# Expert-rank matmuls and first-pair row selection in the router, and the final RMS norm with its output stores

A Trainium2 kernel in raw Bass, reviewed for correctness before it was run.

## The reference

~~~python
import math
import jax, jax.numpy as jnp
from jax import lax
import numpy as np
D_MODEL = 1024
BATCH = 1
SEQ = 256
DEPTH = 1
EPS = 1e-5
HYENA_WIDTH = D_MODEL // 2
SHORT_CONV = 3
FILTER_EMB_DIM = 17
FILTER_BANDS = (FILTER_EMB_DIM - 1) // 2
FILTER_HIDDEN = 64
DECAY_TARGET = 1e-2
FAST_DECAY_PCT = 0.3
SLOW_DECAY_PCT = 1.5
ATTN_HEADS = 4
ATTN_HEAD_DIM = 64
ATTN_V_DIM = 2 * ATTN_HEAD_DIM
ATTN_WIDTH = ATTN_HEADS * ATTN_V_DIM
Q_BLOCK = 128
N_BRANCHES = 2
IN_COLS = 3 * HYENA_WIDTH + 3 * ATTN_WIDTH + N_BRANCHES * D_MODEL
N_EXPERTS = 32
TOP_K = 4
D_EXPERT = D_MODEL
SWIGLU_LIMIT = 7.0
SWIGLU_ALPHA = 1.702
EXPERT_BLOCK = 256
kernel_name = "hybrid_hyena_diffattn_moe_adaln"
def rms_norm(x, g):
    xf = x.astype(jnp.float32)
    y = xf * lax.rsqrt(jnp.mean(xf * xf, axis=-1, keepdims=True) + EPS)
    return (y * g.astype(jnp.float32)).astype(x.dtype)
def short_conv(u, w, b):
    L = u.shape[1]
    up = jnp.pad(u, ((0, 0), (1, 1), (0, 0)))
    return up[:, :L] * w[0] + up[:, 1:L + 1] * w[1] + up[:, 2:] * w[2] + b
def implicit_filters(L, w1, b1, w2, b2, w3, b3, w4, freq):
    f32 = jnp.float32
    t = jnp.linspace(0.0, 1.0, L, dtype=f32)[:, None]
    w = 2.0 * math.pi * jnp.arange(L, dtype=f32)[:, None] / L
    fr = jnp.linspace(1e-4, FILTER_BANDS - 1, FILTER_BANDS, dtype=f32)[None, :]
    z = jnp.concatenate([t, jnp.cos(fr * w), -jnp.sin(fr * w)], axis=-1)
    fq = freq.astype(f32)
    h = jnp.sin(fq * (z @ w1.astype(f32) + b1.astype(f32)))
    h = jnp.sin(fq * (h @ w2.astype(f32) + b2.astype(f32)))
    h = jnp.sin(fq * (h @ w3.astype(f32) + b3.astype(f32)))
    k = h @ w4.astype(f32)
    min_decay = math.log(DECAY_TARGET) / SLOW_DECAY_PCT
    max_decay = math.log(DECAY_TARGET) / FAST_DECAY_PCT
    deltas = jnp.linspace(min_decay, max_decay, HYENA_WIDTH, dtype=f32)
    decay = jnp.exp(-t * jnp.abs(deltas))
    k = k.reshape(L, 2, HYENA_WIDTH) * decay[:, None, :]
    return k[:, 0], k[:, 1]
def two_sided_long_conv(v, k_fwd, k_bwd):
    B, L, C = v.shape
    k_full = jnp.concatenate([k_fwd, jnp.zeros((1, C), jnp.float32), k_bwd[1:][::-1]], axis=0)
    kf = jnp.fft.rfft(k_full, n=2 * L, axis=0)
    vf = jnp.fft.rfft(v.astype(jnp.float32), n=2 * L, axis=1)
    y = jnp.fft.irfft(vf * kf[None], n=2 * L, axis=1)[:, :L]
    return y.astype(v.dtype)
def hyena_branch(u3, conv_w, conv_b, k_fwd, k_bwd, d_skip):
    uc = short_conv(u3, conv_w, conv_b)
    x0, x1, v = jnp.split(uc, 3, axis=-1)
    v = v * x1
    y = two_sided_long_conv(v, k_fwd, k_bwd) + v * d_skip
    return y * x0
def diff_attention(q, k, v, lam, lam_init, subln_g):
    B, L = q.shape[0], q.shape[1]
    nb = L // Q_BLOCK
    scale = 1.0 / math.sqrt(ATTN_HEAD_DIM)
    slopes = 2.0 ** (-8.0 * jnp.arange(1, ATTN_HEADS + 1, dtype=jnp.float32) / ATTN_HEADS)
    pos = jnp.arange(L, dtype=jnp.float32)
    kf = k.astype(jnp.float32)
    vf = v.astype(jnp.float32)
    qb = q.astype(jnp.float32).reshape(B, nb, Q_BLOCK, ATTN_HEADS, 2, ATTN_HEAD_DIM).transpose(1, 0, 2, 3, 4, 5)
    qpos = pos.reshape(nb, Q_BLOCK)
    def block(args):
        q_blk, q_pos = args
        s = jnp.einsum('bqhcd,bkhcd->bhcqk', q_blk, kf) * scale
        dist = jnp.abs(q_pos[:, None] - pos[None, :])
        s = s - slopes[None, :, None, None, None] * dist[None, None, None]
        p = jax.nn.softmax(s, axis=-1)
        a = p[:, :, 0] - lam * p[:, :, 1]
        return jnp.einsum('bhqk,bkhe->bqhe', a, vf)
    out = lax.map(block, (qb, qpos))
    out = out.transpose(1, 0, 2, 3, 4).reshape(B, L, ATTN_HEADS, ATTN_V_DIM)
    out = rms_norm(out, subln_g) * (1.0 - lam_init)
    return out.reshape(B, L, ATTN_WIDTH).astype(q.dtype)
def moe_ffn(h, w_router, b_router, w_gate_up, b_gate_up, w_down, b_down):
    B, L, D = h.shape
    T = B * L
    hf = h.reshape(T, D)
    logits = (hf @ w_router + b_router).astype(jnp.float32)
    top_val, top_idx = lax.top_k(logits, TOP_K)
    gates = jax.nn.softmax(top_val, axis=-1)
    P = T * TOP_K
    flat_e = top_idx.reshape(P)
    order = jnp.argsort(flat_e)
    e_sorted = flat_e[order]
    tok_sorted = (order // TOP_K).astype(jnp.int32)
    w_sorted = gates.reshape(P)[order]
    counts = jnp.zeros((N_EXPERTS,), jnp.int32).at[flat_e].add(1)
    padded = ((counts + EXPERT_BLOCK - 1) // EXPERT_BLOCK) * EXPERT_BLOCK
    pad_end = jnp.cumsum(padded)
    pad_start = pad_end - padded
    raw_start = jnp.cumsum(counts) - counts
    rank = jnp.arange(P, dtype=jnp.int32) - raw_start[e_sorted]
    dest = pad_start[e_sorted] + rank
    n_blocks = -(-P // EXPERT_BLOCK) + N_EXPERTS
    n_rows = n_blocks * EXPERT_BLOCK
    row_tok = jnp.zeros((n_rows,), jnp.int32).at[dest].set(tok_sorted)
    row_w = jnp.zeros((n_rows,), jnp.float32).at[dest].set(w_sorted)
    block_start = jnp.arange(n_blocks, dtype=jnp.int32) * EXPERT_BLOCK
    block_expert = jnp.minimum(jnp.searchsorted(pad_end, block_start, side='right'), N_EXPERTS - 1)
    def expert_block(args):
        toks, wts, e = args
        xb = hf[toks]
        gu = xb @ w_gate_up[e] + b_gate_up[e]
        gate, up = gu[:, :D_EXPERT], gu[:, D_EXPERT:]
        gate = jnp.minimum(gate, SWIGLU_LIMIT)
        up = jnp.clip(up, -SWIGLU_LIMIT, SWIGLU_LIMIT)
        glu = gate * jax.nn.sigmoid(SWIGLU_ALPHA * gate)
        y = ((up + 1.0) * glu) @ w_down[e] + b_down[e]
        return y * wts[:, None].astype(y.dtype)
    ys = lax.map(expert_block, (row_tok.reshape(n_blocks, EXPERT_BLOCK),
                                row_w.reshape(n_blocks, EXPERT_BLOCK), block_expert))
    out = jnp.zeros((T, D), h.dtype).at[row_tok].add(ys.reshape(n_rows, D).astype(h.dtype))
    return out.reshape(B, L, D)
def setup_inputs(seed: int = 0) -> dict:
    key = jax.random.key(seed)
    ks = jax.random.split(key, 32)
    f32 = jnp.float32
    D, HW, E, DE, FH = D_MODEL, HYENA_WIDTH, N_EXPERTS, D_EXPERT, FILTER_HIDDEN
    n = lambda k, shape, s: (jax.random.normal(k, shape, f32) * s)
    return {
        "x": n(ks[0], (BATCH, SEQ, D), 1.0),
        "c": n(ks[1], (BATCH, D), 1.0),
        "w_ada": n(ks[2], (DEPTH, D, 6 * D), 0.5 * D ** -0.5),
        "b_ada": n(ks[3], (DEPTH, 6 * D), 0.02),
        "norm_mix_g": 1.0 + n(ks[4], (DEPTH, D), 0.02),
        "w_in": n(ks[5], (DEPTH, D, IN_COLS), D ** -0.5),
        "b_in": n(ks[6], (DEPTH, IN_COLS), 0.02),
        "hy_conv_w": n(ks[7], (DEPTH, SHORT_CONV, 3 * HW), SHORT_CONV ** -0.5),
        "hy_conv_b": n(ks[8], (DEPTH, 3 * HW), 0.02),
        "filt_w1": n(ks[9], (DEPTH, FILTER_EMB_DIM, FH), FILTER_EMB_DIM ** -0.5),
        "filt_b1": n(ks[10], (DEPTH, FH), 0.02),
        "filt_w2": n(ks[11], (DEPTH, FH, FH), FH ** -0.5),
        "filt_b2": n(ks[12], (DEPTH, FH), 0.02),
        "filt_w3": n(ks[13], (DEPTH, FH, FH), FH ** -0.5),
        "filt_b3": n(ks[14], (DEPTH, FH), 0.02),
        "filt_w4": n(ks[15], (DEPTH, FH, 2 * HW), 0.2 * FH ** -0.5),
        "filt_freq": 1.0 + n(ks[16], (DEPTH, FH), 0.02),
        "hy_d_skip": n(ks[17], (DEPTH, HW), 1.0),
        "lambda_qk": n(ks[18], (DEPTH, 4, ATTN_HEAD_DIM), 0.1),
        "attn_subln_g": 1.0 + n(ks[19], (DEPTH, ATTN_V_DIM), 0.02),
        "w_hy_out": n(ks[20], (DEPTH, HW, D), HW ** -0.5),
        "w_attn_out": n(ks[21], (DEPTH, ATTN_WIDTH, D), ATTN_WIDTH ** -0.5),
        "w_mix_out": n(ks[22], (DEPTH, D, D), D ** -0.5),
        "norm_ffn_g": 1.0 + n(ks[23], (DEPTH, D), 0.02),
        "w_router": n(ks[24], (DEPTH, D, E), D ** -0.5),
        "b_router": n(ks[25], (DEPTH, E), 0.01),
        "w_gate_up": n(ks[26], (DEPTH, E, D, 2 * DE), D ** -0.5),
        "b_gate_up": n(ks[27], (DEPTH, E, 2 * DE), 0.01),
        "w_down": n(ks[28], (DEPTH, E, DE, D), DE ** -0.5),
        "b_down": n(ks[29], (DEPTH, E, D), 0.01),
        "final_norm_g": 1.0 + n(ks[30], (D,), 0.02),
    }
def reference(x, c, w_ada, b_ada, norm_mix_g, w_in, b_in, hy_conv_w, hy_conv_b,
              filt_w1, filt_b1, filt_w2, filt_b2, filt_w3, filt_b3, filt_w4, filt_freq,
              hy_d_skip, lambda_qk, attn_subln_g, w_hy_out, w_attn_out, w_mix_out,
              norm_ffn_g, w_router, b_router, w_gate_up, b_gate_up, w_down, b_down,
              final_norm_g):
    B, L, D = x.shape
    split_idx = [3 * HYENA_WIDTH, 3 * HYENA_WIDTH + ATTN_WIDTH,
                 3 * HYENA_WIDTH + 2 * ATTN_WIDTH, 3 * HYENA_WIDTH + 3 * ATTN_WIDTH]
    for l in range(DEPTH):
        lam_init = 0.8 - 0.6 * math.exp(-0.3 * l)
        mod = jax.nn.silu(c) @ w_ada[l] + b_ada[l]
        shift1, scale1, gate1, shift2, scale2, gate2 = jnp.split(mod[:, None, :], 6, axis=-1)
        h = rms_norm(x, norm_mix_g[l]) * (1.0 + scale1) + shift1
        u = h @ w_in[l] + b_in[l]
        u_hy, q, k, v, g = jnp.split(u, split_idx, axis=-1)
        k_fwd, k_bwd = implicit_filters(L, filt_w1[l], filt_b1[l], filt_w2[l], filt_b2[l],
                                        filt_w3[l], filt_b3[l], filt_w4[l], filt_freq[l])
        y_hy = hyena_branch(u_hy, hy_conv_w[l], hy_conv_b[l], k_fwd, k_bwd, hy_d_skip[l])
        lq = lambda_qk[l].astype(jnp.float32)
        lam = jnp.exp(jnp.sum(lq[0] * lq[1])) - jnp.exp(jnp.sum(lq[2] * lq[3])) + lam_init
        q = q.reshape(B, L, ATTN_HEADS, 2, ATTN_HEAD_DIM)
        k = k.reshape(B, L, ATTN_HEADS, 2, ATTN_HEAD_DIM)
        v = v.reshape(B, L, ATTN_HEADS, ATTN_V_DIM)
        y_at = diff_attention(q, k, v, lam, lam_init, attn_subln_g[l])
        gts = jax.nn.sigmoid(g.reshape(B, L, N_BRANCHES, D))
        merged = gts[:, :, 0] * (y_hy @ w_hy_out[l]) + gts[:, :, 1] * (y_at @ w_attn_out[l])
        x = x + gate1 * (merged @ w_mix_out[l])
        h = rms_norm(x, norm_ffn_g[l]) * (1.0 + scale2) + shift2
        x = x + gate2 * moe_ffn(h, w_router[l], b_router[l], w_gate_up[l], b_gate_up[l],
                                w_down[l], b_down[l])
    return rms_norm(x, final_norm_g)
_drawn_inputs = setup_inputs
def setup_inputs(seed=0):
    import zlib
    import numpy as np
    out = dict(_drawn_inputs(seed))
    spreads = {}
    factors = {'norm_mix_g': 4.453,
     'b_in': 3.666,
     'hy_conv_b': 4.988,
     'filt_b1': 6.622,
     'filt_b2': 8.0,
     'filt_b3': 6.251,
     'filt_freq': 6.417,
     'attn_subln_g': 178.699,
     'norm_ffn_g': 29.92,
     'b_router': 35.92,
     'b_gate_up': 183.743,
     'b_down': 200.0,
     'final_norm_g': 21.405,
     'lambda_qk': 4.197}
    for name, (base, spread) in spreads.items():
        noise = np.random.default_rng([zlib.crc32(name.encode()), seed]).standard_normal(out[name].shape)
        drawn = base * np.exp(spread * noise) if base else spread * noise
        out[name] = __import__('jax').numpy.asarray(drawn.astype(out[name].dtype))
    for name, factor in factors.items():
        out[name] = (out[name] * factor).astype(out[name].dtype)
    return out
~~~

## The kernel before

This version passed the check below.

Parts that the change does not touch are left out, as marked.

~~~python
import math
from contextlib import ExitStack
import concourse.bass as bass
from concourse import mybir
F32 = mybir.dt.float32
I32 = mybir.dt.int32
U32 = mybir.dt.uint32
ALU = mybir.AluOpType
ACT = mybir.ActivationFunctionType
AX = mybir.AxisListType
P = 128
D = 1024
L = 256
TT = L // P
KD = D // P
HW = 512
CT = HW // P
HEADS = 4
E = 32
TOPK = 4
FE = 1024
SLOTS = 64
ITEMS = 48
EXTRA = ITEMS - E
EPS = 1e-5
LAM_INIT = 0.2
SLOPES = [2.0 ** (-8.0 * (h + 1) / HEADS) for h in range(HEADS)]
TWO_PI = 2.0 * math.pi
TAB = {}
# ... lines 30 to 34 left out
TABW = _at
TAB1 = TAB["tri"][0]
C_C, C_BHY, C_BQ, C_BK, C_BG, C_W, C_CB, C_DS, C_SG, C_F, C_BA, C_GM, C_ROW = \
    0, 8, 20, 24, 28, 44, 80, 92, 96, 97, 101, 117, 125
PACKED = ("c", "hy_conv_w", "hy_conv_b", "hy_d_skip", "attn_subln_g", "norm_mix_g", "filt_b1", "filt_b2", "filt_b3",
          "filt_freq", "t_z", "filt_w1", "filt_w2", "filt_w3")
FILT = (("z", L), ("w1", 64), ("w2", 64), ("w3", 64))
# ... lines 42 to 102 left out
def build(nc, a, out):
    with ExitStack() as ctx:
# ... lines 105 to 117 left out
        arena = ctx.enter_context(nc.sbuf_tensor("arena", [P, top[0]], F32))
        table_i = ctx.enter_context(nc.sbuf_tensor("table_i", [1, 64], I32))
        ps = ctx.enter_context(nc.psum_tensor("ps", [P, 8, 512], F32))
# ... lines 121 to 128 left out
        def span(name, off, words):
            o = regions[name][0] + off
            return arena[:, o:o + words]
        ident, tri, iota, ones, lane = tab("ident"), tab("tri"), tab("iota"), tab("ones"), tab("lane32")
        dist = tab("dist").rearrange("p (q k) -> p q k", q=TT)
        ring = [at("ring", 4096 * s, 4096) for s in range(6)]
        NJ, NC = 4, 2
# ... lines 136 to 142 left out
        Y = at("ur", 0, 2048).rearrange("p (f c) -> p f c", f=4)
# ... lines 144 to 171 left out
        lam_rows = at("g2b", 0, 256)
        wr = at("lam").rearrange("p (k e) -> p k e", k=KD)
        wr_scaled = at("cs").rearrange("p (k e) -> p k e", k=KD)
        modc = at("modc").rearrange("p (g q j) -> p g q j", g=3, q=4)
        gate1B, gate2B = at("g1b"), at("g2b")
        gs2 = lambda k: modc[:, 2, k // 4, k % 4:k % 4 + 1]
        sh2 = lambda k: modc[:, 1, 2 + k // 4, k % 4:k % 4 + 1]
        x1 = at("xn").rearrange("p (t d) -> p t d", t=TT)
        sel_bias = at("gub")
        ada_total = span("g1b", 0, 2048)
        tiny_at = [0]
        def tiny(words):
            o = tiny_at[0]
            tiny_at[0] += words
            return at("tiny", o, words)
        ss, rs, ss4 = tiny(2), tiny(2), tiny(4)
        lamcol, lam2, negm, sums, rinv, rlam = tiny(1), tiny(2), tiny(4), tiny(4), tiny(4), tiny(2)
        oss, ors, nwt = tiny(4), tiny(4), tiny(8)
        log = tiny(64).rearrange("p (t e) -> p t e", t=TT)
        oh_words = tiny(256)
        oh = oh_words.rearrange("p (k t e) -> p k t e", k=TOPK, t=TT)
        wrk = tiny(64).rearrange("p (t e) -> p t e", t=TT)
        top8 = tiny(16).rearrange("p (t k) -> p t k", t=TT)
        where8 = tiny(16).rearrange("p (t k) -> p t k", t=TT)
        which = tiny(8).rearrange("p (k t) -> p k t", k=TOPK)
        gexp = tiny(8).rearrange("p (k t) -> p k t", k=TOPK)
        gsum, gden = tiny(2), tiny(2)
        gk = tiny(8).rearrange("p (k t) -> p k t", k=TOPK)
        pk = tiny(8).rearrange("p (k t) -> p k t", k=TOPK)
        M = tiny(64).rearrange("p (t e) -> p t e", t=TT)
        G = tiny(64).rearrange("p (t e) -> p t e", t=TT)
        nov, exc, inc, tmpe = tiny(32), tiny(48), tiny(32), tiny(32)
        cntT = at("g1b", 384, 128)
        ef = tiny(ITEMS)
        ohI = tiny(ITEMS + 2)
        pairs_f = tiny(3)
        cmpI = at("g1b", 512, 512).rearrange("p (i e) -> p i e", i=EXTRA)
        pos_k = at("g1b", 0, 256).rearrange("p (k t e) -> p k t e", k=TOPK, t=TT)
        rank = tiny(64).rearrange("p (t e) -> p t e", t=TT)
        wrk2 = tiny(64).rearrange("p (t e) -> p t e", t=TT)
        cntT2 = at("cs", 0, 128)
        mrs = tiny(4).rearrange("p (t e) -> p t e", t=TT)
        M01, rank01 = tiny(4).rearrange("p (t e) -> p t e", t=TT), tiny(4).rearrange("p (t e) -> p t e", t=TT)
        mixed_gate, squares = tab("dist"), at("kf", 2024, 512)
        GT = oh_words
        hTp = at("ht", 0, 1024).rearrange("p (k s) -> p k s", k=KD)
        Sel = at("ht", 1024, 256).rearrange("p (t s) -> p t s", t=TT)
        Wt = at("ht", 1280, 256).rearrange("p (t s) -> p t s", t=TT)
        Wtmp = at("ht", 1536, 256).rearrange("p (t s) -> p t s", t=TT)
        Pw = at("ht", 1792, 256).rearrange("p (t q) -> p t q", t=TT)
        actT = tab("dist").rearrange("p (j s) -> p j s", j=4)
        actT2 = at("actT2").rearrange("p (j s) -> p j s", j=4)
        u_sb, s_sb, g_sb = at("kf", 2024, 512), at("g1b", 0, 512), at("g1b", 512, 512)
        t_sb = act_o = u_sb
        mask = at("mask").rearrange("p (i s) -> p i s", i=2)
        fin = at("xn").rearrange("p (t d) -> p t d", t=TT)
        zT = at("sc", 0, 256)
        w1, w2, w3 = at("sc", 256, 64), at("sc", 320, 64), at("sc", 384, 64)
# ... lines 230 to 232 left out
            return prmT[p0:p1, c:c + 1]
        def sem(name):
            return ctx.enter_context(nc.semaphore(name))
        names = """tab_in late_in x_in prm_in filt_in w4_in ada_half in_half decay_in dft_in inv_in ada_in lam_in bv_in br_in wr_in gain_in
            gub_in bd_in fg_in out_done bd_sb
            pad_zero sig_c silu_c
            f1_ps f2_ps f3_ps f4_ps ang_1 ang_2 ang_3 hid_1 hid_2 hid_3 filt_sb
            weighted x_sq xn_rdy xT_ps ada_used ada0_sb ada1_sb ada2_sb mc_ps
            mc_sb h1_sb h1_act kA_ps kN_ps kB_ps kA_sb kf_done
            u_ps u_sb v_sb vT_rdy vt_ps vt_sb V_ps Y_rdy yT_ps yhy_rdy lam_a lam_e
            s_ps s_sb negm_rdy exp_done a_rdy aT_ps aT_sb o_ps o_sq on_rdy oT_ps oT_sb
            rb_ps rb_sb pj_ps pj_sb gat_rdy mix_ps x1_rdy out0_done x1_sq  x1T_ps bc_sb x1T_dve x1T_act exc_sb
            log_ps top_rdy top_exp m_rdy rank_ps cnt_ps cnt_sb ex_ps g_all gt_ps gt_sb tables sel0_rdy m01_rdy ga0_act ga0_dve
            consumed tr_done sc_done ga_done pt_done
            g_rdy sig_rdy act_rdy actT_rdy y_rdy ga_sb pt_sb sel_rdy wt_rdy mask_rdy
            sc_part fin_sq fin_rs fin_act fin_rdy loop_y dve_step act_step dve_loop half_used half_in""".split()
        S = {n: sem(n) for n in names}
        s_front = [sem(f"front_in{j}") for j in range(6)]
        s_slot = [sem(f"slot_in{k}") for k in range(11)]
        s_last = [sem(f"last_down_in{c}") for c in range(4)]
        pj_bank = (0, 1, 4, 5)
        class Steps:
            def __init__(self, eng, s, base=0):
                self.eng, self.s, self.base, self.n = eng, s, base, 0
            def __call__(self, ins):
                ins.then_inc(self.s, 1)
                self.n += 1
                self.eng.wait_ge(self.s, self.base + self.n)
            def start(self, ins):
                ins.then_inc(self.s, 1)
                self.n += 1
# ... lines 264 to 274 left out
        blocks += [("in", j, 0) for j in range(6, 10)] + [("hy", 0, 0), ("att", 0, 0), ("mix", 0, 0), ("mix", 1, 0)]
        where = {b: n for n, b in enumerate(blocks)}
        def front_count(b):
            return 16 * (where[b] // 6 + 1 + (b == ("mix", 1, 0)))
# ... lines 279 to 297 left out
        in8, in9, hy, att, mix0, mix1 = (ring[where[b] % 6] for b in blocks[-6:])
        front_words = lambda b: ring[where[b] % 6] if b[0] in ("ada", "in") else block_view(b)
        slots = [in8, span("dft", 0, 4096), in9, span("kt", 0, 4096), hy, att, span("ur", 4096, 4096), span("ur", 0, 4096),
                 mix0, mix1, span("x", 0, 4096)]
        HALVED = 9
        NS = len(slots)
        A0, DA, B0, DB, PAIR = 0, NJ, NJ + NC, 2 * NJ + NC, 2 * (NJ + NC)
        FIXED = E // 2 - 1
        L_B, L_DA, L_DB = NJ, 2 * NJ, 2 * NJ + NC
# ... lines 307 to 322 left out
        def _(sp):
# ... lines 324 to 406 left out
            def looped_pair(p, e_a, e_b):
                sp.wait_ge(S["loop_y"], p)
                for j in range(NJ):
                    free(p, j)
# ... lines 411 to 423 left out
                return sp.value_load(table_i[0:1, bass.ds(index, 1)], min_val=0, max_val=E - 1)
            first_again, landed, _ = place(0, DB + 1)
            sp.wait_ge(S["half_used"], 1)
            sp.dma_start(first_again[:, 0:2048], w_dn[1, 1][:, 0:2048]).then_inc(S["half_in"], 16)
            free(0, DB + 1)
            sp.dma_start(first_again[:, 2048:4096], w_dn[1, 1][:, 2048:4096]).then_inc(landed, 16)
            for p in range(1, FIXED):
                pair_of(p, 2 * p, 2 * p + 1)
            sp.wait_ge(S["tables"], 2)
            n_pairs = sp.value_load(table_i[0:1, 48:49], min_val=E // 2, max_val=ITEMS // 2)
            with sp.Fori(FIXED, n_pairs) as p:
                looped_pair(p, expert_of(p * 2), expert_of(p * 2 + 1))
            q = sp.value_load(table_i[0:1, 49:50], min_val=E // 2 - 1, max_val=ITEMS // 2 - 1)
            sp.wait_ge(S["consumed"], used(q, NJ))
            sp.dma_start(fgB, a["final_norm_g"][:].partition_broadcast(P)).then_inc(S["fg_in"], 16)
            for n, h in enumerate((1, 0)):
                sp.wait_ge(S["fin_rdy"], n + 1)
                sp.dma_start(out[0, P:2 * P, 512 * h:512 * (h + 1)], fin[:, 1, 512 * h:512 * (h + 1)])\
                    .then_inc(S["out_done"], 16)
            sp.wait_ge(S["out0_done"], 16 * 2)
            sp.wait_ge(S["out_done"], 16 * 2)
        @block.gpsimd
        def _(pool):
            pool.wait_ge(S["filt_sb"], TT)
            pool.wait_ge(S["kB_ps"], 2)
            nc.gpsimd.memset(uraw[:, :, 0:1], 0.0).then_inc(S["pad_zero"], 1)
            nc.gpsimd.memset(uraw[:, :, 257:258], 0.0).then_inc(S["pad_zero"], 1)
        @block.tensor
        def _(pe):
            mm = pe.matmul
            def bank(b, n=512, o=0):
                return ps[:, b, o:o + n]
            def front_in(b):
                pe.wait_ge(s_front[where[b] % 6], front_count(b))
                return block_view(b)
            pe.wait_ge(S["filt_in"], 16)
            mm(ps[0:64, 0, 0:256], w1[0:17, :], zT[0:17, :], start=True, stop=True).then_inc(S["f1_ps"], 1)
            pe.wait_ge(S["hid_1"], 1)
            mm(ps[0:64, 1, 0:256], w2[0:64, :], hid[0:64, :], start=True, stop=True).then_inc(S["f2_ps"], 1)
            def ada_first(b, j):
                w = block_view(("ada", 0, j))
# ... lines 465 to 475 left out
            def ada_sum(g, b):
                pe.wait_ge(S["weighted"], 4 * g)
                for q in range(4):
                    last = mm(ps[32 * q:32 * q + 32, b, :], ones[:, 0:32], ada_total[:, q * 512:(q + 1) * 512],
                              start=True, stop=True)
                last.then_inc(S["ada_used"], 1)
            def ada_cols(g, b):
# ... lines 483 to 494 left out
            pe.wait_ge(S["hid_2"], 1)
            mm(ps[0:64, 2, 0:256], w3[0:64, :], hid[0:64, :], start=True, stop=True).then_inc(S["f3_ps"], 1)
            ada_first(3, 1)
            pe.wait_ge(S["hid_3"], 1)
            pe.wait_ge(S["w4_in"], 16)
            for t in range(TT):
                for s in range(2):
                    mm(bank(4 + 2 * s + t), hid[0:64, t * P:(t + 1) * P], w4[0:64, s * HW:(s + 1) * HW],
                       start=True, stop=True).then_inc(S["f4_ps"], 1)
            pe.wait_ge(S["tab_in"], 16)
            pe.wait_ge(S["xn_rdy"], 1)
# ... lines 506 to 684 left out
            def mixed(t, c0, n, k):
                w = mix[0][:, k, c0:c0 + n] if k < 4 else mix[1][:, c0 // 512, k - 4, c0 % 512:c0 % 512 + n]
                return mm(bank(7 if c0 == 768 else 2 * t + c0 // 512, n), merged[:, k, t * P:(t + 1) * P], w,
                          start=(k == 0), stop=(k == KD - 1), skip_group_check=True)
            pe.wait_ge(S["pj_sb"], 6)
            for k in range(4):
# ... lines 691 to 730 left out
            residual_turned(1, range(4, KD)).then_inc(S["x1T_ps"], 1)
            router(0, range(4, KD)).then_inc(S["log_ps"], 1)
            pe.wait_ge(S["x1T_dve"], 2)
            router(1, range(4))
            pe.wait_ge(S["x1T_act"], 2)
            router(1, range(4, KD)).then_inc(S["log_ps"], 1)
            def add_x1(t, h):
                mm(bank(2 * t + h), ident, x1[:, t, h * 512:(h + 1) * 512], start=True, stop=False, skip_group_check=True)
            def biases(s):
                for h in range(2):
                    for b in range(2):
                        mm(ps[64 * h:64 * h + 64, 4 + b, :], mask[E * b:E * b + E, s, :],
                           sel_bias[E * b:E * b + E, h * 512:(h + 1) * 512], start=True, stop=False)
            def ranks(o, m):
                n = m.shape[2]
                mm(bank(1, n, o), tri, m[:, 0, :], start=True, stop=True)
                mm(bank(1, n, o + n), ones, m[:, 0, :], start=True, stop=False)
                return mm(bank(1, n, o + n), tri, m[:, 1, :], start=False, stop=True)
            pe.wait_ge(S["gub_in"], 32)
            pe.wait_ge(S["mask_rdy"], 1)
            biases(0)
            pe.wait_ge(S["m01_rdy"], 1)
            ranks(0, M01).then_inc(S["rank_ps"], 1)
            def gather0(t, c):
                for k in (2 * c, 2 * c + 1):
                    last = mm(bank(7 - c % 2, 128, (c // 2) * 256 + (k % 2) * 128), xn[:, t, k * P:(k + 1) * P], Sel[:, t, :],
                              start=(t == 0 and k % 2 == 0), stop=(t == 1), skip_group_check=True)
                return last
            def counts():
                pe.wait_ge(S["m_rdy"], 1)
                ranks(64, M)
                mm(bank(1, 32, 192), ones, M[:, 0, :], start=True, stop=False)
                mm(bank(1, 32, 192), ones, M[:, 1, :], start=False, stop=True)
                for t in range(TT):
                    last = mm(ps[0:32, 1, 256:384], M[:, t, :], ones, start=(t == 0), stop=(t == TT - 1))
                last.then_inc(S["cnt_ps"], 1)
            def expert_sums():
                pe.wait_ge(S["cnt_sb"], 2)
                mm(bank(1, 48, 384), cntT2[0:E, :], tri[0:E, 0:48], start=True, stop=True).then_inc(S["ex_ps"], 1)
            def gather(p):
                pe.wait_ge(S["sel_rdy"], p + 1)
# ... lines 772 to 781 left out
            def gate_up_block(p, s, j):
# ... lines 783 to 785 left out
                for kk in range(2):
                    k = 2 * j + kk
                    for b in range(2):
                        for h in range(2):
                            o = kk * 2048 + b * 1024 + h * 512
                            last = mm(ps[64 * h:64 * h + 64, 4 + b, :], hTp[:, k, s * 64:(s + 1) * 64],
                                      w[:, o:o + 512], start=False, stop=(k == KD - 1))
                    if first and kk == 0:
                        last.then_inc(S["half_used"], 1)
                last.then_inc(S["consumed"], 1)
            def gate_up(p, s):
# ... lines 797 to 803 left out
            def down(pieces, act=actT, out_bank=6):
                n = KD // len(pieces)
                for c, (rows, landed, count) in enumerate(pieces):
                    pe.wait_ge(landed, count)
                    for qq in range(n):
# ... lines 809 to 849 left out
            def expert_weights_turned():
                pe.wait_ge(S["g_all"], TOPK)
                for t in range(TT):
                    last = pe.transpose(ps[0:E, 6, 128 * t:128 + 128 * t], G[:, t, :], ident)
# ... lines 854 to 872 left out
            def down_b(p):
# ... lines 874 to 880 left out
                if isinstance(p, int) and p == 0:
                    pe.wait_ge(S["half_in"], 16)
                down([place(p, DB + c) for c in range(NC)])
            pe.wait_ge(S["act_rdy"], 1)
# ... lines 885 to 928 left out
            pe.wait_ge(S["pt_sb"], n_pairs)
            pe.wait_ge(S["loop_y"], n_pairs)
            scattered(0, 0, True).then_inc(S["sc_part"], 1)
            pe.wait_ge(S["y_rdy"], n_pairs * 2)
            for t, h in ((0, 1), (1, 0), (1, 1)):
                scattered(t, h, True).then_inc(S["sc_part"], 1)
        @block.scalar
        def _(act):
            A = nc.scalar.activation
# ... lines 938 to 951 left out
            for t in range(TT):
                A(xn[:, t, :], x[:, t, :], ACT.Square, accum_out=ss[:, t:t + 1]).then_inc(S["x_sq"], 1)
            sine(1)
            sine(2)
# ... lines 956 to 1011 left out
            for j in range(2 * HEADS):
# ... lines 1013 to 1030 left out
                if j in (4, 7):
# ... lines 1032 to 1035 left out
                    A(at("bv"), ps[:, 6 + t, :], ACT.Square).then_inc(S["o_sq"], 1)
            for n, g in enumerate((at("uc", 2048, 1024), at("ur", 2048, 1024))):
                act.wait_ge(S["u_sb"], 16 + 2 * n)
                A(g, g, ACT.Sigmoid).then_inc(S["gat_rdy"], 1)
# ... lines 1040 to 1044 left out
            def row_squares(t, h, ready):
# ... lines 1046 to 1048 left out
                A(squares, x1[:, t, 512 * h:512 * (h + 1)], ACT.Square,
                  accum_out=ss4[:, 2 * t + h:2 * t + h + 1]).then_inc(S["x1_sq"], 1)
            def columns_in(t, half):
                act.wait_ge(S["x1T_ps"], 1 + t + half * t)
# ... lines 1053 to 1060 left out
            for n in range(2):
                act.wait_ge(S["ga_done"], 2 * n + 1)
                for c in range(2):
                    k = 4 * n + c
                    last = A(hTp[:, k, :], ps[:, 7, (2 * n + c) * P:(2 * n + c + 1) * P], ACT.Identity, scale=gs2(k), bias=sh2(k))
                last.then_inc(S["ga0_act"], 1)
            act.wait_ge(S["top_rdy"], 1)
            A(gexp, gexp, ACT.Exp).then_inc(S["top_exp"], 1)
            def sigmoid(i):
                act.wait_ge(S["g_rdy"], i + 1)
                A(s_sb, g_sb, ACT.Sigmoid, scale=1.702).then_inc(S["sig_rdy"], 1)
            def act_copy(i, dst=actT):
                act.wait_ge(S["tr_done"], i + 1)
                A(dst.rearrange("p j s -> p (j s)"), ps[:, 7, :], ACT.Copy).then_inc(S["actT_rdy"], 1)
            def gathered_half(p, half):
                act.wait_ge(S["ga_done"], p * 2 + (half + 3))
                for kk in range(4):
                    k = 4 * half + kk
                    last = A(hTp[:, k, :], ps[:, 7 - half, kk * P:(kk + 1) * P], ACT.Identity,
                             scale=gs2(k), bias=sh2(k))
                last.then_inc(S["ga_sb"], 1)
            def gathered(p):
# ... lines 1083 to 1091 left out
                gathered(p + 1)
                act_copy(p * 2 + 1)
            def looped_pair(p):
                sigmoid(p * 2)
                act_copy(p * 2)
                sigmoid(p * 2 + 1)
                gathered(p + 1)
                act_copy(p * 2 + 1, actT2)
            pair_of(0)
            with act.Fori(1, FIXED) as p:
                pair_of(p)
            act.wait_ge(S["tables"], 2)
            n_pairs = act.value_load(table_i[0:1, 48:49], min_val=E // 2, max_val=ITEMS // 2)
            with act.Fori(FIXED, n_pairs) as p:
                looped_pair(p)
            for t in range(TT):
                for h in range(2):
                    act.wait_ge(S["sc_part"], 2 * t + h + 1)
                    A(junk[:, 512 * (2 * t + h):512 * (2 * t + h + 1)], ps[:, 2 * t + h, :], ACT.Square,
                      accum_out=ss4[:, 2 * t + h:2 * t + h + 1]).then_inc(S["fin_sq"], 1)
            act.wait_ge(S["fin_rs"], 1)
            for h in range(2):
                A(fin[:, 0, 512 * h:512 * (h + 1)], fin[:, 0, 512 * h:512 * (h + 1)], ACT.Copy, scale=rs[:, 0:1])\
                    .then_inc(S["fin_act"], 1)
                act.wait_ge(S["fin_act"], h + 1)
                act.dma_start(out[0, 0:P, 512 * h:512 * (h + 1)], fin[:, 0, 512 * h:512 * (h + 1)])\
                    .then_inc(S["out0_done"], 16)
        @block.vector
        def _(v):
            V = nc.vector
            step = Steps(v, S["dve_step"])
            def rstd1(dst, src, n, done=None):
                m, t = nwt[:, 0:1], nwt[:, 4:5]
                step(V.tensor_scalar(m, src, -0.5 / n, -0.5 * EPS, ALU.mult, ALU.add))
                step(V.tensor_scalar(dst.bitcast(I32), m.bitcast(I32), -0.5, float(0x5F3759DF - 1077936128), ALU.mult, ALU.add))
                for n in range(3):
                    step(V.scalar_tensor_tensor(t, dst, m, dst, ALU.mult, ALU.mult))
                    last = V.scalar_tensor_tensor(dst, t, 1.5, dst, ALU.add, ALU.mult)
                    if n < 2 or done is None:
                        step(last)
                if done is not None:
                    last.then_inc(done, 1)
            def rstd_start(dst, src, n):
                w = dst.shape[1]
                m = nwt[:, 0:w]
                step(V.tensor_scalar(m, src, 1.0 / n, EPS, ALU.mult, ALU.add))
                step(V.tensor_scalar(dst.bitcast(I32), m.bitcast(I32), -0.5, float(0x5F3759DF), ALU.mult, ALU.add))
            def rstd_round(dst, done=None):
                w = dst.shape[1]
                m, t = nwt[:, 0:w], nwt[:, 4:4 + w]
                step(V.scalar_tensor_tensor(t, dst, -0.5, dst, ALU.mult, ALU.mult))
                step(V.tensor_tensor(t, t, m, ALU.mult))
# ... lines 1144 to 1146 left out
                else:
                    last.then_inc(done, 1)
            def rstd(dst, src, n, done=None):
                rstd_start(dst, src, n)
                rstd_round(dst)
                rstd_round(dst)
                rstd_round(dst, done)
            def angle(n, src):
                step(V.tensor_scalar(ang[0:64, :], src, col(C_F + n - 1, 0, 64), col(C_F + 3, 0, 64), ALU.add, ALU.mult))
# ... lines 1156 to 1167 left out
            step(V.tensor_tensor(cb, at("cs", 0, 8), prmT[:, C_C:C_C + 8], ALU.mult))
            sig(v, V.tensor_copy(cs, cb.unsqueeze(2).to_broadcast([P, KD, 32])), "silu_c", 1)
            v.wait_ge(S["x_sq"], TT)
            rstd(rs, ss, D)
            v.wait_ge(S["hid_1"], 1)
            v.wait_ge(S["f2_ps"], 1)
            angle(2, ps[0:64, 1, 0:256])
            step(V.tensor_scalar(xn[:, 0, :], x[:, 0, :], rs[:, 0:1], None, ALU.mult))
            V.tensor_scalar(xn[:, 1, :], x[:, 1, :], rs[:, 1:2], None, ALU.mult).then_inc(S["xn_rdy"], 1)
            v.wait_ge(S["hid_2"], 1)
            v.wait_ge(S["f3_ps"], 1)
# ... lines 1179 to 1307 left out
            def head_scale(t):
                if t:
                    v.wait_ge(S["oT_ps"], t)
                V.tensor_tensor(on.rearrange("p (h e) -> p h e", h=HEADS),
                                ps[:, 6 + t, :].rearrange("p (h e) -> p h e", h=HEADS),
                                ors.unsqueeze(2).to_broadcast([P, HEADS, P]), ALU.mult).then_inc(S["on_rdy"], 1)
            def head_turned(t):
                v.wait_ge(S["oT_ps"], t + 1)
# ... lines 1316 to 1328 left out
            for j in range(1, 2 * HEADS):
# ... lines 1330 to 1335 left out
                if j == 1:
                    gs_cols = at("modc", 32, KD).unsqueeze(2).to_broadcast([P, KD, E])
                    v.wait_ge(S["rb_ps"], 1)
                    v.wait_ge(S["br_in"], 16)
                    sig(v, V.tensor_tensor(at("br"), at("br"), ps[:, 2, 0:E], ALU.add), "rb_sb", 1)
                    sig(v, V.tensor_tensor(wr_scaled, wr, gs_cols, ALU.mult), "rb_sb", 2)
                elif j == 5:
                    head_squares(0)
                    rstd_start(ors, oss, P)
                    rstd_round(ors)
                elif j == 6:
                    rstd_round(ors)
                    rstd_round(ors)
            head_turned(0)
            head_squares(1)
            rstd(ors, oss, P)
            head_scale(1)
            head_turned(1)
# ... lines 1354 to 1362 left out
            def rows_of(p):
                src = ohI[:, bass.ds(p * 2, 2)] if not isinstance(p, int) else ohI[:, 2 * p:2 * p + 2]
                V.tensor_copy(mask, src.unsqueeze(2).to_broadcast([P, 2, SLOTS])).then_inc(S["mask_rdy"], 1)
            def residual(t, c0, n, ready, count):
                v.wait_ge(S["mix_ps"], ready)
# ... lines 1368 to 1380 left out
            columns_in(1, 2)
            residual(1, 768, 256, 5, 5)
            v.wait_ge(S["x1_sq"], 2 * TT)
            row_halves = ss4.rearrange("p (t h) -> p t h", t=TT)
            step(V.tensor_tensor(ss, row_halves[:, :, 0], row_halves[:, :, 1], ALU.add))
            rstd(rs, ss, D)
            for t in range(TT):
                v.wait_ge(S["log_ps"], TT)
                step(V.scalar_tensor_tensor(log[:, t, :], ps[:, 0, E * t:E * t + E], rs[:, t:t + 1], at("br"),
                                            ALU.mult, ALU.add))
            for t in range(TT):
                step(V.max(top8[:, t, :], log[:, t, :]))
            for t in range(TT):
                step(V.max_index(where8[:, t, :].bitcast(U32), top8[:, t, :], log[:, t, :]))
            step(V.tensor_copy(which, where8[:, :, 0:TOPK].rearrange("p t k -> p k t").bitcast(U32)))
            step(V.tensor_tensor(oh, iota[:, 0:E].unsqueeze(1).unsqueeze(1).to_broadcast([P, TOPK, TT, E]),
                                 which.unsqueeze(3).to_broadcast([P, TOPK, TT, E]), ALU.is_equal))
            sig(v, V.tensor_reduce(M01, oh[:, :, :, 0:2].rearrange("p k t e -> p t e k"), AX.X, ALU.add), "m01_rdy", 1)
            step(V.tensor_tensor(mrs, M01, rs.unsqueeze(2).to_broadcast([P, TT, 2]), ALU.mult))
            v.wait_ge(S["rank_ps"], 1)
            step(V.tensor_copy(rank01, ps[:, 1, 0:4].rearrange("p (t e) -> p t e", t=TT)))
            for t in range(TT):
                for e in range(2):
                    last = V.tensor_scalar(Sel[:, t, e * SLOTS:(e + 1) * SLOTS], iota[:, 0:SLOTS],
                                           rank01[:, t, e:e + 1], mrs[:, t, e:e + 1], ALU.is_equal, ALU.mult)
                    if e == 0:
                        step.start(last)
                    else:
                        v.wait_ge(S["dve_step"], step.n)
                        last.then_inc(S["sel_rdy" if t else "sel0_rdy"], 1)
            sig(v, V.tensor_reduce(M, oh.rearrange("p k t e -> p t e k"), AX.X, ALU.add), "m_rdy", 1)
            topv = top8[:, :, 0:TOPK].rearrange("p t k -> p k t")
            sig(v, V.tensor_tensor(gexp, topv, topv[:, 0, :].unsqueeze(1).to_broadcast([P, TOPK, TT]), ALU.subtract),
                "top_rdy", 1)
            def columns_gathered(n):
                v.wait_ge(S["ga_done"], 2 * n + 2)
# ... lines 1417 to 1423 left out
            def blocks_beyond(dst, cnt, tmp, signal=None):
                step(V.tensor_scalar(dst, cnt, 64.0, None, ALU.is_gt))
                for n, edge in enumerate((128.0, 192.0)):
                    step(V.tensor_scalar(tmp, cnt, edge, None, ALU.is_gt))
                    ins = V.tensor_tensor(dst, dst, tmp, ALU.add)
# ... lines 1429 to 1433 left out
            def positions():
                step(V.tensor_tensor(inc, exc[:, 0:E], nov, ALU.add))
                step(V.tensor_tensor(tmpe, exc[:, 0:E], tab("item")[:, 0:E], ALU.subtract))
                step(V.tensor_scalar(tmpe, tmpe, 31.0, None, ALU.add))
                wide = lambda c: c.unsqueeze(1).to_broadcast([P, TT, E])
                step(V.tensor_scalar(wrk, rank, 64.0, None, ALU.is_ge))
                step(V.tensor_tensor(wrk, wrk, wide(tmpe), ALU.mult))
                step(V.tensor_tensor(wrk, wrk, wide(tab("item")[:, 0:E]), ALU.add))
                step(V.scalar_tensor_tensor(wrk2, wrk, 64.0, rank, ALU.mult, ALU.add))
                for k in range(TOPK):
                    step(V.tensor_tensor(pos_k[:, k, :, :], oh[:, k, :, :], wrk2, ALU.mult))
                step(V.tensor_reduce(pk, pos_k, AX.X, ALU.add))
            def activate(i, done, st):
                v.wait_ge(S["consumed"], done)
# ... lines 1448 to 1452 left out
            def select(st):
                for k in range(TOPK):
                    for t in range(TT):
                        s = pk[:, k, t:t + 1]
                        if k == 0:
                            ins = V.tensor_scalar(Sel[:, t, :], iota, s, None, ALU.is_equal)
                        else:
                            ins = V.scalar_tensor_tensor(Sel[:, t, :], iota, s, Sel[:, t, :], ALU.is_equal, ALU.add)
                        st(ins)
                for t in range(TT):
                    ins = V.tensor_scalar(Sel[:, t, :], Sel[:, t, :], rs[:, t:t + 1], None, ALU.mult)
                    if t == TT - 1:
                        ins.then_inc(S["sel_rdy"], 1)
                    else:
                        st(ins)
            def weigh(st):
                for k in range(TOPK):
                    for t in range(TT):
                        dst = Wt if k == 0 else Wtmp
# ... lines 1472 to 1508 left out
            def item_tables():
# ... lines 1510 to 1513 left out
                step(V.memset(ohI[:, ITEMS:ITEMS + 2], 0.0))
                step(V.tensor_scalar(ohI[:, E:ITEMS], ef[:, E:ITEMS], lane, None, ALU.is_equal))
                step(V.tensor_scalar(tmpe[:, 0:8], tab("odd"), exc[:, 40:41], None, ALU.is_le))
                step(V.tensor_reduce(pairs_f[:, 0:1], tmpe[:, 0:8], AX.X, ALU.add))
                step(V.tensor_scalar(pairs_f[:, 0:1], pairs_f[:, 0:1], float(E // 2), None, ALU.add))
                sig(v, V.tensor_copy(table_i[0:1, 0:ITEMS], ef[0:1, :]), "tables", 1)
# ... lines 1520 to 1526 left out
            def pair_of(p, st):
# ... lines 1528 to 1530 left out
                else:
                    y_copy(used(p, 0), 1, 6, "loop_y")
                    activate(p * 2, used(p, DA), st)
                    v.wait_ge(S["pt_done"], p)
# ... lines 1535 to 1539 left out
                if not isinstance(p, int):
                    v.wait_ge(S["sc_done"], p)
                y_copy(used(p, B0), 0, 6, "loop_y" if isinstance(p, int) else None)
                if isinstance(p, int):
                    expert_weights()
# ... lines 1545 to 1548 left out
            def looped_pair(p, st):
# ... lines 1550 to 1560 left out
                placed(p)
                y_copy(used(p, PAIR), 1, 5, "loop_y")
            pair_of(0, step)
            down_bias_scaled()
            PER = 2 * 2 + (TOPK * TT + TOPK - 2) + 1 + (TOPK * TT + 1)
            with v.Fori(1, FIXED) as p:
                st = Steps(v, S["dve_loop"], p * PER - PER)
                pair_of(p, st)
                assert st.n == PER, (st.n, PER)
            y_copy(used(FIXED, 0), 1)
            v.wait_ge(S["tables"], 2)
            n_pairs = v.value_load(table_i[0:1, 48:49], min_val=E // 2, max_val=ITEMS // 2)
            with v.Fori(FIXED, n_pairs) as p:
                st = Steps(v, S["dve_loop"], p * PER - PER)
                looped_pair(p, st)
                assert st.n == PER, (st.n, PER)
            v.wait_ge(S["fg_in"], 16)
            def scaled_by_g(t, h):
                v.wait_ge(S["fin_sq"], 2 * t + h + 1)
                step(V.tensor_tensor(fin[:, t, 512 * h:512 * (h + 1)], ps[:, 2 * t + h, :], fgB[:, 512 * h:512 * (h + 1)],
                                     ALU.mult))
            scaled_by_g(0, 0)
            scaled_by_g(0, 1)
            scaled_by_g(1, 0)
            v.wait_ge(S["fin_sq"], 4)
            halves = ss4.rearrange("p (t h) -> p t h", t=TT)
            step(V.tensor_tensor(ss, halves[:, :, 0], halves[:, :, 1], ALU.add))
            rstd(rs, ss, D, S["fin_rs"])
            v.wait_ge(S["fin_rs"], 1)
            V.scalar_tensor_tensor(fin[:, 1, 512:1024], ps[:, 3, :], rs[:, 1:2], fgB[:, 512:1024], ALU.mult, ALU.mult)\
                .then_inc(S["fin_rdy"], 1)
            V.tensor_scalar(fin[:, 1, 0:512], fin[:, 1, 0:512], rs[:, 1:2], None, ALU.mult).then_inc(S["fin_rdy"], 1)
def kernel(**inputs):
    import numpy as np
    import concourse.bacc as bacc
    from concourse.bass_utils import run_bass_kernel_spmd
    nc = bacc.Bacc("TRN2", target_bir_lowering=False, num_devices=1, dynamic_dma_scratch_size=1024)
    arrays, aps = {}, {}
    given = {name: np.asarray(value) for name, value in list(inputs.items()) + list(host_tables().items())}
    given["t_cols"], given["t_filt"] = columns(given), filter_pack(given)
    for name in PACKED:
        del given[name]
    for name, v in given.items():
# ... lines 1604 to 1615 left out
        aps[name] = nc.dram_tensor("in_" + name, v.shape, mybir.dt.from_np(v.dtype), kind="ExternalInput").ap()
    out = nc.dram_tensor("out_0", (1, L, D), F32, kind="ExternalOutput").ap()
# ... lines 1618 to 1621 left out
~~~

## The change

The change shortens two serial stretches of the kernel. In the router, a two-expert one-hot is built ahead of the full one, the rank computation takes two matmuls instead of three, and the ranks are used straight from PSUM as per-partition scalars. At the end, the reciprocal root mean square comes from a ScalarE `Sqrt`, a VectorE reciprocal and one Newton round, with the mean of the first half row prepared early. The four output stores are redistributed over the SP and Activation queues.

~~~diff
--- before.py
+++ after.py
@@ -183,9 +183,9 @@
         def tiny(words):
             o = tiny_at[0]
             tiny_at[0] += words
             return at("tiny", o, words)
-        ss, rs, ss4 = tiny(2), tiny(2), tiny(4)
+        ss, rs, ss4, fin_pre, root = tiny(2), tiny(2), tiny(4), tiny(2), tiny(2)
         lamcol, lam2, negm, sums, rinv, rlam = tiny(1), tiny(2), tiny(4), tiny(4), tiny(4), tiny(2)
         oss, ors, nwt = tiny(4), tiny(4), tiny(8)
         log = tiny(64).rearrange("p (t e) -> p t e", t=TT)
         oh_words = tiny(256)
@@ -210,9 +210,10 @@
         rank = tiny(64).rearrange("p (t e) -> p t e", t=TT)
         wrk2 = tiny(64).rearrange("p (t e) -> p t e", t=TT)
         cntT2 = at("cs", 0, 128)
         mrs = tiny(4).rearrange("p (t e) -> p t e", t=TT)
-        M01, rank01 = tiny(4).rearrange("p (t e) -> p t e", t=TT), tiny(4).rearrange("p (t e) -> p t e", t=TT)
+        M01 = tiny(4).rearrange("p (t e) -> p t e", t=TT)
+        oh01 = at("g1b", 256, 16).rearrange("p (k t e) -> p k t e", k=TOPK, t=TT)
         mixed_gate, squares = tab("dist"), at("kf", 2024, 512)
         GT = oh_words
         hTp = at("ht", 0, 1024).rearrange("p (k s) -> p k s", k=KD)
         Sel = at("ht", 1024, 256).rearrange("p (t s) -> p t s", t=TT)
@@ -244,9 +245,9 @@
             rb_ps rb_sb pj_ps pj_sb gat_rdy mix_ps x1_rdy out0_done x1_sq  x1T_ps bc_sb x1T_dve x1T_act exc_sb
             log_ps top_rdy top_exp m_rdy rank_ps cnt_ps cnt_sb ex_ps g_all gt_ps gt_sb tables sel0_rdy m01_rdy ga0_act ga0_dve
             consumed tr_done sc_done ga_done pt_done
             g_rdy sig_rdy act_rdy actT_rdy y_rdy ga_sb pt_sb sel_rdy wt_rdy mask_rdy
-            sc_part fin_sq fin_rs fin_act fin_rdy loop_y dve_step act_step dve_loop half_used half_in""".split()
+            sc_part fin_sq fin_pre fin_root fin_rs fin_act fin_rdy loop_y dve_step act_step dve_loop half_used half_in""".split()
         S = {n: sem(n) for n in names}
         s_front = [sem(f"front_in{j}") for j in range(6)]
         s_slot = [sem(f"slot_in{k}") for k in range(11)]
         s_last = [sem(f"last_down_in{c}") for c in range(4)]
@@ -435,14 +436,16 @@
                 looped_pair(p, expert_of(p * 2), expert_of(p * 2 + 1))
             q = sp.value_load(table_i[0:1, 49:50], min_val=E // 2 - 1, max_val=ITEMS // 2 - 1)
             sp.wait_ge(S["consumed"], used(q, NJ))
             sp.dma_start(fgB, a["final_norm_g"][:].partition_broadcast(P)).then_inc(S["fg_in"], 16)
-            for n, h in enumerate((1, 0)):
-                sp.wait_ge(S["fin_rdy"], n + 1)
-                sp.dma_start(out[0, P:2 * P, 512 * h:512 * (h + 1)], fin[:, 1, 512 * h:512 * (h + 1)])\
-                    .then_inc(S["out_done"], 16)
-            sp.wait_ge(S["out0_done"], 16 * 2)
-            sp.wait_ge(S["out_done"], 16 * 2)
+            sp.wait_ge(S["fin_rdy"], 1)
+            sp.dma_start(out[0, P:2 * P, 512:1024], fin[:, 1, 512:1024]).then_inc(S["out_done"], 16)
+            sp.wait_ge(S["fin_act"], 1)
+            sp.dma_start(out[0, 0:P, 0:512], fin[:, 0, 0:512]).then_inc(S["out_done"], 16)
+            sp.wait_ge(S["fin_rdy"], 2)
+            sp.dma_start(out[0, P:2 * P, 0:512], fin[:, 1, 0:512]).then_inc(S["out_done"], 16)
+            sp.wait_ge(S["out0_done"], 16)
+            sp.wait_ge(S["out_done"], 16 * 3)
         @block.gpsimd
         def _(pool):
             pool.wait_ge(S["filt_sb"], TT)
             pool.wait_ge(S["kB_ps"], 2)
@@ -742,11 +745,10 @@
                         mm(ps[64 * h:64 * h + 64, 4 + b, :], mask[E * b:E * b + E, s, :],
                            sel_bias[E * b:E * b + E, h * 512:(h + 1) * 512], start=True, stop=False)
             def ranks(o, m):
                 n = m.shape[2]
-                mm(bank(1, n, o), tri, m[:, 0, :], start=True, stop=True)
-                mm(bank(1, n, o + n), ones, m[:, 0, :], start=True, stop=False)
-                return mm(bank(1, n, o + n), tri, m[:, 1, :], start=False, stop=True)
+                mm(bank(1, 2 * n, o), tri, m.rearrange("p t e -> p (t e)"), start=True, stop=False, skip_group_check=True)
+                return mm(bank(1, n, o + n), ones, m[:, 0, :], start=False, stop=True, skip_group_check=True)
             pe.wait_ge(S["gub_in"], 32)
             pe.wait_ge(S["mask_rdy"], 1)
             biases(0)
             pe.wait_ge(S["m01_rdy"], 1)
@@ -1103,20 +1105,24 @@
             act.wait_ge(S["tables"], 2)
             n_pairs = act.value_load(table_i[0:1, 48:49], min_val=E // 2, max_val=ITEMS // 2)
             with act.Fori(FIXED, n_pairs) as p:
                 looped_pair(p)
+            A(root[:, 0:1], ones[:, 0:1], ACT.Sqrt)
             for t in range(TT):
                 for h in range(2):
                     act.wait_ge(S["sc_part"], 2 * t + h + 1)
                     A(junk[:, 512 * (2 * t + h):512 * (2 * t + h + 1)], ps[:, 2 * t + h, :], ACT.Square,
                       accum_out=ss4[:, 2 * t + h:2 * t + h + 1]).then_inc(S["fin_sq"], 1)
+                act.wait_ge(S["fin_pre"], t + 1)
+                act.wait_ge(S["fin_sq"], 2 * t + 2)
+                A(root[:, t:t + 1], ss4[:, 2 * t + 1:2 * t + 2], ACT.Sqrt, scale=1.0 / D, bias=fin_pre[:, t:t + 1])\
+                    .then_inc(S["fin_root"], 1)
             act.wait_ge(S["fin_rs"], 1)
             for h in range(2):
                 A(fin[:, 0, 512 * h:512 * (h + 1)], fin[:, 0, 512 * h:512 * (h + 1)], ACT.Copy, scale=rs[:, 0:1])\
                     .then_inc(S["fin_act"], 1)
-                act.wait_ge(S["fin_act"], h + 1)
-                act.dma_start(out[0, 0:P, 512 * h:512 * (h + 1)], fin[:, 0, 512 * h:512 * (h + 1)])\
-                    .then_inc(S["out0_done"], 16)
+            act.wait_ge(S["fin_act"], 2)
+            act.dma_start(out[0, 0:P, 512:1024], fin[:, 0, 512:1024]).then_inc(S["out0_done"], 16)
         @block.vector
         def _(v):
             V = nc.vector
             step = Steps(v, S["dve_step"])
@@ -1392,14 +1398,16 @@
                 step(V.max(top8[:, t, :], log[:, t, :]))
             for t in range(TT):
                 step(V.max_index(where8[:, t, :].bitcast(U32), top8[:, t, :], log[:, t, :]))
             step(V.tensor_copy(which, where8[:, :, 0:TOPK].rearrange("p t k -> p k t").bitcast(U32)))
-            step(V.tensor_tensor(oh, iota[:, 0:E].unsqueeze(1).unsqueeze(1).to_broadcast([P, TOPK, TT, E]),
-                                 which.unsqueeze(3).to_broadcast([P, TOPK, TT, E]), ALU.is_equal))
-            sig(v, V.tensor_reduce(M01, oh[:, :, :, 0:2].rearrange("p k t e -> p t e k"), AX.X, ALU.add), "m01_rdy", 1)
+            chosen = lambda dst, n: step(V.tensor_tensor(dst, iota[:, 0:n].unsqueeze(1).unsqueeze(1).to_broadcast([P, TOPK, TT, n]),
+                                                         which.unsqueeze(3).to_broadcast([P, TOPK, TT, n]), ALU.is_equal))
+            chosen(oh01, 2)
+            sig(v, V.tensor_reduce(M01, oh01.rearrange("p k t e -> p t e k"), AX.X, ALU.add), "m01_rdy", 1)
             step(V.tensor_tensor(mrs, M01, rs.unsqueeze(2).to_broadcast([P, TT, 2]), ALU.mult))
+            chosen(oh, E)
             v.wait_ge(S["rank_ps"], 1)
-            step(V.tensor_copy(rank01, ps[:, 1, 0:4].rearrange("p (t e) -> p t e", t=TT)))
+            rank01 = ps[:, 1, 0:4].rearrange("p (t e) -> p t e", t=TT)
             for t in range(TT):
                 for e in range(2):
                     last = V.tensor_scalar(Sel[:, t, e * SLOTS:(e + 1) * SLOTS], iota[:, 0:SLOTS],
                                            rank01[:, t, e:e + 1], mrs[:, t, e:e + 1], ALU.is_equal, ALU.mult)
@@ -1578,15 +1586,21 @@
             def scaled_by_g(t, h):
                 v.wait_ge(S["fin_sq"], 2 * t + h + 1)
                 step(V.tensor_tensor(fin[:, t, 512 * h:512 * (h + 1)], ps[:, 2 * t + h, :], fgB[:, 512 * h:512 * (h + 1)],
                                      ALU.mult))
+            def first_half_mean(t):
+                v.wait_ge(S["fin_sq"], 2 * t + 1)
+                sig(v, V.tensor_scalar(fin_pre[:, t:t + 1], ss4[:, 2 * t:2 * t + 1], 1.0 / D, EPS, ALU.mult, ALU.add), "fin_pre", t + 1)
+            first_half_mean(0)
             scaled_by_g(0, 0)
             scaled_by_g(0, 1)
+            first_half_mean(1)
             scaled_by_g(1, 0)
             v.wait_ge(S["fin_sq"], 4)
-            halves = ss4.rearrange("p (t h) -> p t h", t=TT)
-            step(V.tensor_tensor(ss, halves[:, :, 0], halves[:, :, 1], ALU.add))
-            rstd(rs, ss, D, S["fin_rs"])
+            step(V.scalar_tensor_tensor(nwt[:, 0:2], ss4.rearrange("p (t h) -> p t h", t=TT)[:, :, 1], 1.0 / D, fin_pre, ALU.mult, ALU.add))
+            v.wait_ge(S["fin_root"], 2)
+            step(V.reciprocal(rs, root))
+            rstd_round(rs, S["fin_rs"])
             v.wait_ge(S["fin_rs"], 1)
             V.scalar_tensor_tensor(fin[:, 1, 512:1024], ps[:, 3, :], rs[:, 1:2], fgB[:, 512:1024], ALU.mult, ALU.mult)\
                 .then_inc(S["fin_rdy"], 1)
             V.tensor_scalar(fin[:, 1, 0:512], fin[:, 1, 0:512], rs[:, 1:2], None, ALU.mult).then_inc(S["fin_rdy"], 1)
~~~

## The check

The check is the build for the chip, then a run in the instruction-level simulator with its race detector on. The run must end, and the outputs must be finite and agree with the reference within bounds. The ways it can end:

A. it passes
B. a data race: two accesses to the same memory (SBUF, PSUM or DRAM) that nothing orders, a PSUM bank conflict among them
C. a semaphore race: a wait that different increments can meet, or an increment or clear that is not ordered with a wait and can change what the wait sees
D. deadlock or hang: instructions wait on each other for ever, whether the build finds the cycle, the simulator stops, or the run times out
E. NaN or inf turns up in an output or on the way
F. wrong values: finite, but they differ from the reference by more than the check allows
G. a read of memory that was never written or still holds another tile's data, or an access out of bounds
H. the build refuses the kernel: no space, an operand or instruction that the hardware rules do not allow, or a check of the builder such as low-precision accumulation
I. the chip stops the program with an error

## The review, before the run

**Ranks in PSUM bank 1.** This place deserves the least trust. The `rank01` copy is gone, so the four `Sel` instructions read `ps[:, 1, 0:4]` directly as pointer scalars. The write is ordered by `v.wait_ge(S["rank_ps"], 1)`, which sits on the second matmul, and matmuls finish in order.

The next visible PE write to bank 1 is `counts()`. It opens with `pe.wait_ge(S["m_rdy"], 1)`, and `m_rdy` comes from a VectorE reduce issued after all four `Sel` instructions. `gather0` uses banks 6 and 7, and `biases` uses 4 and 5. `add_x1(0, 1)` also targets bank 1, but it cannot precede the reads of the later ranks and of `ex_ps` in that bank. No PE write meets these reads.

A pointer scalar in PSUM is legal: the Trainium skill's PSUM page does not count pointer scalars toward the single PSUM tensor input. Both scalars of each instruction are fp32.

**Accumulation in `ranks`.** The first matmul covers 2n columns with `start=True`. It clears the bank's bits, then writes tri·m0 and tri·m1 and sets their bits. The second adds ones·m0 to columns n..2n with `start=False`, so it accumulates. The result equals the old three-matmul form.

- For `M01` the columns are 0..4, and for `M` they are 64..128.
- `p t e -> p (t e)` merges contiguous words.
- Columns o..o+n never receive a `stop`. Both matmuls carry `skip_group_check=True`, and `stop` changes no data. The remaining doubt is how the simulator books this.

**Scratch.** `tiny` gains 2+2 words and loses the 4 of `rank01`, so its total is unchanged. `oh01` takes g1b words 256..272. `pos_k` ends at 256, `cntT` begins at 384 and `cmpI` at 512, so these do not overlap. `s_sb` covers 0..512, but ScalarE writes it only after `g_rdy`, long after `oh01` was reduced. `gate1B` is the earlier tenant. VectorE has passed `v.wait_ge(S["x1_sq"], 2 * TT)`, so the residuals that need it are done.

**One-hot order.** `chosen(oh01, 2)` is stepped before the `M01` reduce. `chosen(oh, E)` is stepped before the `M` reduce. The shapes are [P, 4, 2, n].

**Final norm, deadlock trace.** ScalarE does squares 1 and 2, then waits for `fin_pre` 1. VectorE produces that after `fin_sq` 1 alone. ScalarE takes its first root and does square 3. VectorE's `first_half_mean(1)` needs `fin_sq` 3, which does not depend on `fin_pre` 2. ScalarE does square 4, waits for `fin_pre` 2 and takes the second root. VectorE then passes `fin_sq` 4 and `fin_root` 2. There is no cycle.

**Final norm, data.**
- `ss4[:, 2t+1]` is read on ScalarE after `fin_sq >= 2t+2`.
- `fin_pre` is read after its own semaphore, and `root` after `fin_root` 2.
- The warm-up `Sqrt` writes `root[:, 0:1]`. The real root overwrites it on the same engine, after a wait on later ScalarE completions.
- VectorE reads each word of `ss4` only after `fin_sq` shows ScalarE's write of that word complete.
- Each VectorE read of a PSUM bank follows that bank's square through `fin_sq`.

**Numerics.** `fin_pre` is the first-half sum over D plus EPS, and `root` is sqrt(mean + EPS). `nwt[:, 0:2]` holds the same mean + EPS that `rstd_round` reads as `m`. One round y(1.5 − 0.5·m·y²) squares away most of the table error. The mean is positive, so the reciprocal is safe.

**Stores.** SP sends (1, second half) at `fin_rdy` 1, (0, first half) at `fin_act` 1 and (1, first half) at `fin_rdy` 2. ScalarE sends (0, second half) after `fin_act` 2. All four quarters are covered once. Three SP stores give 48 and SP waits for `16 * 3`. One ScalarE store gives 16 and SP waits for 16. `fin_act` is raised only by ScalarE, in order, so SP's wait for 1 means the first half.

**Semaphores.** Two more make 156 by name, out of the 256 on the core, of which some are reserved.

Chances: A 0.86, B 0.04, C 0.01, D 0.01, E 0.01, F 0.02, G 0.01, H 0.03, I 0.01

Forecast: A

## The result

The version passed the check. It also gave the right result on a Trainium2 chip.

## Which parts matter

Each of these was run through the same check:

- the change without its part at lines 439 to 748 (from `for n, h in enumerate((1, 0)):`) of the kernel before: deadlocked ("DeadlockException: Deadlock detected! / simulate(): machine quiescent with 5 timeline(s) still parked — deadlock: /   core 0 I-5580: parked on SemWait { wait: SyncWait { sync_type: semaphore, id: 97, ant_name: Some("barrier_Pool_Activation_PE_DVE_SP_release"), wait_mode: sem_ge_imm, wait_value: Some(1), wait_reg: None }, receive_overhead_ns: 4 }")
- the change without its part at lines 1112 to 1118 (from `act.wait_ge(S["fin_rs"], 1)`) of the kernel before: deadlocked ("DeadlockException: Deadlock detected! / simulate(): machine quiescent with 12 timeline(s) still parked — deadlock: /   core 0 I-4347: parked on SemWait { wait: SyncWait { sync_type: semaphore, id: 226, ant_name: Some("fin_rs"), wait_mode: sem_ge_imm, wait_value: Some(1), wait_reg: None }, receive_overhead_ns: 8 }")

## Why

**Store counts on the two queues.** SP now sends three output quarters and waits for `16 * 3` on `out_done`. ScalarE sends one and raises `out0_done` to 16, which SP awaits with `sp.wait_ge(S["out0_done"], 16)`. The first left-out run shows that ScalarE's side cannot change alone.

In that run SP keeps its old ending, while ScalarE keeps the new one. ScalarE's last instruction is its single store. SP, after its own two stores, reaches `sp.wait_ge(S["out0_done"], 16 * 2)`, and only 16 can ever arrive. The printed line shows an engine parked on `barrier_Pool_Activation_PE_DVE_SP_release`, as expected when SP never reaches the end. That SP is held at `out0_done` is read from the code, since its own line is not printed.

SP may send fin's first half at `fin_act` 1 because only ScalarE raises that semaphore, in order, and the first copy is `h = 0`.

**The root handshake.** ScalarE squares both halves of row block 0, then waits for `fin_pre` 1 and `fin_sq` 2. VectorE, past its `fg_in` wait, raises `fin_pre` 1 after `fin_sq` 1 alone, so ScalarE goes on. The third square feeds `first_half_mean(1)`, and the fourth precedes the wait for `fin_pre` 2. VectorE then passes `v.wait_ge(S["fin_root"], 2)`, and `rstd_round(rs, S["fin_rs"])` frees ScalarE's `act.wait_ge(S["fin_rs"], 1)`.

In the second left-out run the parked instruction shown waits on `fin_rs`. That fits the loss of the added lines that raise `fin_root`. ScalarE then goes from its squares straight to the `fin_rs` wait. By the code, VectorE stops at `fin_root`, before the Newton round that would raise `fin_rs`; its own line is not printed.

A small slip would close a cycle: if `first_half_mean(0)` stood after `scaled_by_g(1, 0)`, VectorE would wait for `fin_sq` 3. ScalarE's third square comes after its wait for `fin_pre` 1 (not run).

**Ranks read straight from bank 1.** PE's write is ordered by `v.wait_ge(S["rank_ps"], 1)`. By name, PE's next rank write to bank 1 is `ranks(64, M)` in `counts`, after `pe.wait_ge(S["m_rdy"], 1)`; the calls of `counts` and `add_x1` are left out of the print. VectorE raises `m_rdy` from a reduce placed after all four `Sel` instructions. Its queue is first in, first out, so the last PSUM read has ended by then. Moving that reduce ahead of the `Sel` loop could let PE write bank 1 while VectorE reads it, unless a left-out wait, such as one on `sel_rdy`, still held PE back (not run).

**The two-matmul rank.** The first matmul has `start=True` over 2n columns, giving tri·m0 and tri·m1. The second adds ones·m0 on columns n to 2n with `start=False`, where the bits were just set. With `start=True` the second would overwrite tri·m1, and ranks in the second token half would be wrong (not run).

**Numerics.** `root` is sqrt(s2/D + s1/D + EPS), and `nwt[:, 0:2]` holds the same sum. A Newton round leaves about 1.5 times the square of the relative error. If the 58 ULP measured over [1,2) is typical, about 7e-6, some 7e-11 remains before rounding.

**Not settled.** The first left-out run also restored the old three matmuls, and its deadlock says nothing about them. No run isolates `oh01`, the PSUM scalars or the Newton round. The error margin is not shown.

## On a chip

This version gave the right result on a Trainium2 chip. The Trainium skill's "ScalarE: Activation LUTs" page gives `Sqrt` a budget of 65536 ULP, though it measured at most 58 over [1,2). PSUM bank conflicts are among what the check's race detector looks for, and the `m_rdy` wait orders the bank 1 accesses traced above.

## The review in hindsight

The forecast was right. The passing run bears out the trip-by-trip trace of the last stage, with VectorE producing `fin_pre` 1 "after `fin_sq` 1 alone". It went with the count that "Three SP stores give 48" and one ScalarE store gives 16. The first left-out run breaks that count, and the second breaks the `fin_root` end of that trace.

One closure was thin. The review says `add_x1(0, 1)` "cannot precede the reads of the later ranks", but quotes no line, and the calls of `add_x1` are among the left-out lines. It should have been marked as unverified. The `m_rdy` argument also rests on VectorE finishing in order, which the review used without saying so.

It ranked the PSUM scalars as the least trusted place. The deadlocks of the left-out runs bear on the final stage instead and do not test that ranking.

## What to carry to other kernels

When output stores move between queues, recount every completion semaphore on both the raising and the waiting side; the first left-out run hung after only one side was restored. When one engine supplies an early partial result to another that later answers back, walk both streams in order and check that no wait needs an increment which the other engine raises only after a wait that this engine has yet to answer. When an SBUF copy of a PSUM value is dropped, the last consumer of the value becomes a read that the next PE write to that bank must wait for.
